# A change to a kernel

A Trainium2 kernel in Tile. Each change is traced through the code before it is run; then its result is given, and at the end why.

## The inputs

From the reference program:

~~~python
D_MODEL = 1024
BATCH = 1
SEQ = 512
DEPTH = 1
HEAD_DIM = 64
ROPE_DIM = HEAD_DIM // 4
ROPE_THETA = 500000.0
NORM_EPS = 1e-6
ATTN_SCALE = HEAD_DIM ** -0.5
NSA_HEADS = 8
NSA_GROUPS = 2
NSA_REP = NSA_HEADS // NSA_GROUPS
CMP_LEN = 32
CMP_STRIDE = 16
CMP_HIDDEN = 256
SEL_BLOCK = 64
SEL_TOPN = 8
WINDOW = 512
WIN_QBLOCK = 128
NSA_QCHUNK = 64
MOBA_HEADS = 8
MOBA_BLOCK = 256
MOBA_TOPK = 3
MOBA_QCHUNK = 16
PAD_MULT = 256
D_FF = ((-(-8 * D_MODEL // 3)) + 255) // 256 * 256
PLE_DIM = 256
IN_SPLITS = ((NSA_HEADS * HEAD_DIM,) + (NSA_GROUPS * HEAD_DIM,) * 6 + (3 * NSA_HEADS,)
             + (MOBA_HEADS * HEAD_DIM,) * 3 + (D_MODEL, D_MODEL))
IN_COLS = sum(IN_SPLITS)
IN_CUTS = tuple(int(c) for c in np.cumsum(IN_SPLITS)[:-1])
kernel_name = 'hybrid_nsa_moba_swiglu_ple'
_drawn_inputs = setup_inputs
def setup_inputs(seed: int = 0) -> dict:
    key = jax.random.key(seed)
    ks = jax.random.split(key, 25)
    def normal(k, shape, scale):
        return jax.random.normal(k, shape, jnp.float32) * scale
    def gain(k, n):
        return 1.0 + 0.1 * jax.random.normal(k, (DEPTH, n), jnp.float32)
    L, dh = DEPTH, HEAD_DIM
    nsa_w, moba_w = NSA_HEADS * dh, MOBA_HEADS * dh
    return {
        'x': normal(ks[0], (BATCH, SEQ, D_MODEL), 1.0),
        'p': normal(ks[1], (DEPTH, BATCH, SEQ, PLE_DIM), 1.0),
        'positions': jnp.tile(jnp.arange(SEQ, dtype=jnp.int32)[None, :], (BATCH, 1)),
        'g_mix': gain(ks[2], D_MODEL),
        'w_in': normal(ks[3], (L, D_MODEL, IN_COLS), D_MODEL ** -0.5),
        'nsa_q_gain': gain(ks[4], dh),
        'nsa_kc_gain': gain(ks[5], dh),
        'nsa_ks_gain': gain(ks[6], dh),
        'nsa_kw_gain': gain(ks[7], dh),
        'nsa_pe_k': normal(ks[8], (L, CMP_LEN, dh), 0.1),
        'nsa_pe_v': normal(ks[9], (L, CMP_LEN, dh), 0.1),
        'nsa_ck_w1': normal(ks[10], (L, CMP_LEN * dh, CMP_HIDDEN), (CMP_LEN * dh) ** -0.5),
        'nsa_ck_w2': normal(ks[11], (L, CMP_HIDDEN, dh), CMP_HIDDEN ** -0.5),
        'nsa_cv_w1': normal(ks[12], (L, CMP_LEN * dh, CMP_HIDDEN), (CMP_LEN * dh) ** -0.5),
        'nsa_cv_w2': normal(ks[13], (L, CMP_HIDDEN, dh), CMP_HIDDEN ** -0.5),
        'moba_q_gain': gain(ks[14], dh),
        'moba_k_gain': gain(ks[15], dh),
        'w_up_nsa': normal(ks[16], (L, nsa_w, D_MODEL), nsa_w ** -0.5),
        'w_up_moba': normal(ks[17], (L, moba_w, D_MODEL), moba_w ** -0.5),
        'w_out': normal(ks[18], (L, D_MODEL, D_MODEL), D_MODEL ** -0.5),
        'g_ffn': gain(ks[19], D_MODEL),
        'w_ffn_in': normal(ks[20], (L, D_MODEL, 2 * D_FF), D_MODEL ** -0.5),
        'w_ffn_out': normal(ks[21], (L, D_FF, D_MODEL), D_FF ** -0.5),
        'g_ple': gain(ks[22], D_MODEL),
        'w_ple_gate': normal(ks[23], (L, D_MODEL, D_MODEL), D_MODEL ** -0.5),
        'w_ple_proj': normal(ks[24], (L, PLE_DIM, D_MODEL), PLE_DIM ** -0.5),
    }
def setup_inputs(seed=0):
    import zlib
    import numpy as np
    out = dict(_drawn_inputs(seed))
    spreads = {}
    factors = {'nsa_q_gain': 7.878,
     'nsa_kc_gain': 8.0,
     'nsa_ks_gain': 8.0,
     'nsa_kw_gain': 8.0,
     'nsa_pe_k': 8.0,
     'nsa_pe_v': 4.021,
     'moba_q_gain': 7.311,
     'moba_k_gain': 7.804,
     'g_ple': 3.466}
    for name, (base, spread) in spreads.items():
        noise = np.random.default_rng([zlib.crc32(name.encode()), seed]).standard_normal(out[name].shape)
        drawn = base * np.exp(spread * noise) if base else spread * noise
        out[name] = __import__('jax').numpy.asarray(drawn.astype(out[name].dtype))
    for name, factor in factors.items():
        out[name] = (out[name] * factor).astype(out[name].dtype)
    return out
~~~

## The kernel

This version passes the check below.

~~~python
from contextlib import ExitStack
import numpy as np
import concourse.bass as bass
import concourse.tile as tile
from concourse import mybir
from concourse._compat import with_exitstack
from concourse.masks import make_identity
F32 = mybir.dt.float32
F32R = mybir.dt.float32r
I32 = mybir.dt.int32
AF = mybir.ActivationFunctionType
OP = mybir.AluOpType
AX = mybir.AxisListType
PSUM = bass.MemoryType.PSUM
S = 512
D = 1024
KT = D // 128
QT = S // 128
DH = 64
DFF = 2816
NF = DFF // 128
EPS = 1e-6
NCMP = 32
CH = 256
BIG = 1.0e30
INV_FREQ = [float.fromhex(v) for v in (
    "0x1.0000000000000p+0", "0x1.8d275e0000000p-3", "0x1.3411900000000p-5", "0x1.ddee9c0000000p-8",
    "0x1.72ba440000000p-10", "0x1.1f91f00000000p-12", "0x1.be21880000000p-15", "0x1.5a0f4e0000000p-17")]
TWO_PI_PARTS = (6.25, 0.033203125, -1.78813934326171875e-05, -2.0e-09)
def split_two_pi():
    from fractions import Fraction
    rest = Fraction(6283185307179586476925286766559, 10 ** 30)
    parts = []
    for _ in range(6):
        e = 0
        while rest * 2 ** e < 32:
            e += 1
        q = int(rest * 2 ** e)
        parts.append(float(Fraction(q, 2 ** e)))
        rest -= Fraction(q, 2 ** e)
    return parts
class Weights:
    def __init__(self, nc, pool, units):
        self.nc, self.pool, self.units = nc, pool, units
        self.raw, self.done = {}, {}
        self.n_raw = self.n_split = self.n_get = 0
        self.low_on_pool = False
    def load(self, upto):
        while self.n_raw < min(upto, len(self.units)):
            i = self.n_raw
            src, n = self.units[i][1], self.units[i][2]
            t = self.pool.tile([128, 1024], F32, name=f"wr{i}", tag="wr", bufs=3)
            for a, b in self.pieces(i, n):
                self.nc.sync.dma_start(t[:, a:b], src[:, a:b])
            self.raw[i] = t
            self.n_raw += 1
    def pieces(self, i, n):
        return [(0, n // 2), (n // 2, n)] if i == 0 else [(0, n)]
    def split(self, upto):
        while self.n_split < min(upto, len(self.units)):
            i = self.n_split
            self.load(i + 1)
            n = self.units[i][2]
            t = self.raw.pop(i)
            h = self.pool.tile([128, 1024], F32R, name=f"wh{i}", tag="wh", bufs=2)
            l = self.pool.tile([128, 1024], F32R, name=f"wl{i}", tag="wl", bufs=2)
            eng = self.nc.gpsimd if self.low_on_pool else self.nc.vector
            for a, b in self.pieces(i, n):
                self.nc.scalar.activation(h[:, a:b], t[:, a:b], AF.Copy)
                eng.tensor_sub(l[:, a:b], t[:, a:b], h[:, a:b].bitcast(F32))
            self.done[i] = (h, l)
            self.n_split += 1
    def ahead(self):
        self.split(self.n_get + 1)
    def get(self, key):
        i = self.n_get
        assert self.units[i][0] == key, (self.units[i][0], key)
        self.n_get += 1
        self.split(i + 2)
        self.load(i + 5)
        return self.done.pop(i)
def run(gen):
    for _ in gen:
        pass
def weave(main, side, ratio=1.0):
    acc, alive = 0.0, True
    for _ in main:
        acc += ratio
        while acc >= 1.0 and alive:
            acc -= 1.0
            try:
                next(side)
            except StopIteration:
                alive = False
        yield
    if alive:
        yield from side
def chain(*gens):
    for g in gens:
        yield from g
@with_exitstack
def hybrid_kernel(ctx: ExitStack, tc: tile.TileContext, a, out):
    nc = tc.nc
    cp = ctx.enter_context(tc.tile_pool(name="cp", bufs=1))
    big = ctx.enter_context(tc.tile_pool(name="big", bufs=18))
    wp = ctx.enter_context(tc.tile_pool(name="wp", bufs=3))
    pp = ctx.enter_context(tc.tile_pool(name="pp", bufs=2))
    sp = ctx.enter_context(tc.tile_pool(name="sp", bufs=5))
    ps = ctx.enter_context(tc.tile_pool(name="ps", bufs=1, space=PSUM))
    if MS is not None:
        ctx.enter_context(tc.manual_schedule(engines=MS))
    V, A, G, T = nc.vector, nc.scalar, nc.gpsimd, nc.tensor
    def t8(name, dt=F32R):
        return big.tile([128, 4, 512], dt, name=name, tag="t8")
    def t2(name, dt=F32):
        return sp.tile([128, 512], dt, name=name, tag="t2")
    def t5(name, dt=F32):
        return pp.tile([128, 1280], dt, name=name, tag="t5")
    def bank(name, tag="mm", dt=F32):
        return ps.tile([128, 512], dt, name=name, tag=tag, bufs=4 if tag == "mm" else 2)
    def small(name, shape, dt=F32, bufs=2):
        return sp.tile(shape, dt, name=name, tag=name.rstrip("0123456789_"), bufs=bufs)
    units = []
    for nm, n in (("qn", 1024),):
        units += [((nm, i), a[nm][i], n) for i in range(4)]
    units += [(("kvc", i), a["kvc"][i], 1024) for i in range(2)]
    units += [(("cb", i), a["cb"][i], 512) for i in range(4)]
    hw = [(("k1", i), a["k1"][i], 1024) for i in range(4)] + [(("v1", i), a["v1"][i], 1024) for i in range(4)]
    for i in range(4):
        units += [(("cc", i), a["cc"][i], 560)] + hw[2 * i:2 * i + 2]
    units += [(("ga", i), a["ga"][i], 1024) for i in range(16)]
    for nm in ("qm", "km", "vm"):
        units += [((nm, i), a[nm][i], 1024) for i in range(4)]
    for nm, c in (("un", 4), ("um", 4), ("wo", 8), ("fi", 44)):
        units += [((nm, i), a[nm][i], 1024) for i in range(c)]
    for o in range(8):
        for j in range(3):
            n = 1024 if j < 2 else 768
            units.append((("fo", o * 3 + j), a["fo"][o][:, j * 1024:j * 1024 + n], n))
    units += [(("pj", i), a["pj"][i], 1024) for i in range(2)]
    units += [(("pg", i), a["pg"][i], 1024) for i in range(8)]
    W = Weights(nc, wp, units)
    x_in = [t8(f"xin{i}", F32) for i in range(2)]
    warm = cp.tile([128, 1], F32, name="warm")
    V.memset(warm, 0.0)
    A.activation(warm, warm, AF.Sin)
    gv = cp.tile([128, 3, KT], F32, name="gv")
    nc.sync.dma_start(gv, a["gv"])
    pos_i = cp.tile([128, 5], I32, name="pos_i")
    xh = [t8(f"xh{i}") for i in range(2)]
    xl = [t8(f"xl{i}") for i in range(2)]
    def norm_split(src, gain, h, l):
        V.tensor_scalar(h, src, gain, None, op0=OP.mult)
        V.scalar_tensor_tensor(l, src, gain, h.bitcast(F32), op0=OP.mult, op1=OP.subtract)
    ssum = cp.tile([128, 512], F32, name="ssum")
    def add_square(src, first):
        if first:
            A.activation(ssum, src, AF.Square)
        else:
            q = t2("sqx")
            A.activation(q, src, AF.Square)
            G.tensor_tensor(ssum, ssum, q, op=OP.add)
    for kt in range(KT):
        src = x_in[kt // 4][:, kt % 4, :]
        nc.sync.dma_start(src, a["xT"][kt])
        if kt == 0:
            W.load(1)
        if kt == 2:
            nc.sync.dma_start(pos_i, a["pos"])
        if kt % 2 == 1:
            W.load(min(kt // 2 + 1, 3))
        norm_split(src, gv[:, 0, kt:kt + 1], xh[kt // 4][:, kt % 4, :], xl[kt // 4][:, kt % 4, :])
        if kt == 0:
            W.split(1)
        add_square(src, kt == 0)
    ident = cp.tile([128, 128], F32, name="ident")
    make_identity(nc, ident)
    identr = cp.tile([128, 128], F32R, name="identr")
    V.tensor_copy(identr, ident)
    ones = cp.tile([128, 128], F32, name="ones")
    V.memset(ones, 1.0)
    hg = cp.tile([128, 6, DH], F32, name="hg")
    nc.sync.dma_start(hg, a["hg"].rearrange("(o h) d -> o h d", o=1).broadcast_to([128, 6, DH]))
    pe = cp.tile([128, 2, 2, 16], F32, name="pe")
    nc.sync.dma_start(pe, a["pe"])
    G.tensor_scalar(hg[:, 0], hg[:, 0], -0.125, None, op0=OP.mult)
    G.tensor_scalar(hg[:, 4], hg[:, 4], -0.125, None, op0=OP.mult)
    big_mask = cp.tile([128, 512], F32, name="big_mask")
    G.memset(big_mask, 0.0)
    G.affine_select(big_mask[:, 384:512], big_mask[:, 384:512], pattern=[[-1, 128]], base=0,
                    channel_multiplier=1, compare_op=OP.is_ge, fill=BIG)
    cmp_one = cp.tile([128, QT, NCMP], F32, name="cmp_one")
    cmp_big = cp.tile([128, QT, NCMP], F32, name="cmp_big")
    G.memset(cmp_one, 1.0)
    G.memset(cmp_big, 0.0)
    for t, f in ((cmp_one, 0.0), (cmp_big, BIG)):
        G.affine_select(t, t, pattern=[[128, QT], [-16, NCMP]], base=-31, channel_multiplier=1,
                        compare_op=OP.is_ge, fill=f)
    cs2 = cp.tile([128, 5, 16], F32, name="cs2")
    sn2 = cp.tile([128, 5, 16], F32, name="sn2")
    def rope_tables():
        pf = small("rp_", [128, 5], bufs=1)
        V.tensor_copy(pf, pos_i)
        fr = small("rf_", [128, 8], bufs=1)
        for i, f in enumerate(INV_FREQ):
            V.memset(fr[:, i:i + 1], f)
        ang = small("ra_", [128, 5, 8], bufs=1)
        for i in range(5):
            V.tensor_scalar(ang[:, i, :], fr, pf[:, i:i + 1], None, op0=OP.mult)
        kk = small("rk_", [128, 5, 8], bufs=1)
        V.tensor_scalar(kk, ang, 1.0 / (2.0 * np.pi), 12582912.0, op0=OP.mult, op1=OP.add)
        V.tensor_scalar(kk, kk, -12582912.0, None, op0=OP.add)
        for part in split_two_pi():
            V.scalar_tensor_tensor(ang, kk, -part, ang, op0=OP.mult, op1=OP.add)
        pi = 3.1415925
        V.tensor_scalar(ang, ang, pi, -pi, op0=OP.min, op1=OP.max)
        ab = small("rb_", [128, 5, 8], bufs=1)
        V.scalar_tensor_tensor(ab, ang, -1.0, ang, op0=OP.mult, op1=OP.max)
        V.tensor_scalar(ab, ab, -1.0, float(np.pi / 2), op0=OP.mult, op1=OP.add)
        A.activation(sn2[:, :, 8:16], ang, AF.Sin)
        A.activation(cs2[:, :, 0:8], ab, AF.Sin)
        G.tensor_copy(cs2[:, :, 8:16], cs2[:, :, 0:8])
        G.tensor_scalar(sn2[:, :, 0:8], sn2[:, :, 8:16], -1.0, None, op0=OP.mult)
    rope_tables()
    def rms_stats(name, want_half=True):
        b = bank(name + "b", "s")
        for i in range(QT):
            T.matmul(b[:, i:i + 1], ssum[:, i * 128:(i + 1) * 128], ones[:, 0:1], start=True, stop=True)
        ms = small("ms_", [128, QT])
        V.tensor_scalar(ms, b[:, :QT], 1.0 / D, EPS, op0=OP.mult, op1=OP.add)
        rn = cp.tile([128, QT], F32, name=name + "rn")
        G.tensor_tensor(rn, ms, half_neg[:, :QT], op=OP.pow)
        rhn = cp.tile([128, QT], F32, name=name + "rh")
        V.tensor_scalar(rhn, rn, 0.5, None, op0=OP.mult)
        c = bank(name + "c", "s")
        dg = t2("dg")
        for i in range(QT):
            V.tensor_scalar(dg[:, i * 128:(i + 1) * 128], ident, rhn[:, i:i + 1], None, op0=OP.mult)
            T.matmul(c[:, i * 128:(i + 1) * 128], ones, dg[:, i * 128:(i + 1) * 128], start=True, stop=True)
        rb = cp.tile([128, 512], F32, name="rb", tag="rb", bufs=1)
        V.tensor_copy(rb, c)
        return rb, rn, rhn
    half_neg = cp.tile([128, 8], F32, name="half_neg")
    V.memset(half_neg, -0.5)
    def xk(kt):
        return xh[kt // 4][:, kt % 4, :], xl[kt // 4][:, kt % 4, :]
    def natural(nm, n, banks):
        for u in range(4):
            wh, wl = W.get((nm, u))
            for tt in range(QT):
                sl = slice(tt * 128, (tt + 1) * 128)
                for j in range(2):
                    kt = 2 * u + j
                    h, l = xk(kt)
                    mh, ml = wh[:, j * n:(j + 1) * n], wl[:, j * n:(j + 1) * n]
                    o = banks[tt][:, :n]
                    T.matmul(o, h[:, sl], mh, start=kt == 0, stop=False)
                    T.matmul(o, h[:, sl], ml, start=False, stop=False)
                    T.matmul(o, l[:, sl], mh, start=False, stop=kt == KT - 1)
                yield
    def tmm(o, wh, wl, j, h, l, start, stop):
        sl = slice(j * 128, (j + 1) * 128)
        T.matmul(o, wh[:, sl], h, start=start, stop=False)
        T.matmul(o, wh[:, sl], l, start=False, stop=False)
        T.matmul(o, wl[:, sl], h, start=False, stop=stop)
    def ttile(key, o, kts=KT):
        wh, wl = W.get(key)
        for kt in range(KT):
            h, l = xk(kt)
            tmm(o, wh, wl, kt, h, l, kt == 0, kt == KT - 1)
            yield
    def head_norm(items, nh, np_, gain):
        n = nh * DH
        p = slice(0, np_)
        v3 = lambda t: t.rearrange("p (h d) -> p h d", d=DH)
        es = []
        et = t8("et", F32) if len(items) > 1 else None
        for k, (src, ti, rn, r2, dst) in enumerate(items):
            e = (et[:, k, :] if et is not None else t2("e"))[p, :n]
            A.activation(e, src, AF.Square)
            ss = small("ss_", [128, 8], bufs=4)
            V.tensor_reduce(ss[p, :nh], v3(e), axis=AX.X, op=OP.add)
            V.tensor_scalar(ss[p, :nh], ss[p, :nh], r2, EPS, op0=OP.mult, op1=OP.add)
            f = small("hf_", [128, 8], bufs=4)
            G.tensor_tensor(f[p, :nh], ss[p, :nh], half_neg[p, :nh], op=OP.pow)
            if rn is not None:
                V.tensor_scalar(f[p, :nh], f[p, :nh], rn, None, op0=OP.mult)
            V.tensor_tensor(v3(e), v3(src), f[p, :nh].unsqueeze(2).to_broadcast([np_, nh, DH]), op=OP.mult)
            es.append(e)
        for e, (src, ti, rn, r2, dst) in zip(es, items):
            e3 = v3(e)
            V.tensor_tensor(e3, e3, gain[p].unsqueeze(1).to_broadcast([np_, nh, DH]), op=OP.mult)
            w = t2("rope")[p]
            ra = w[:, 0:nh * 16].rearrange("p (h d) -> p h d", d=16)
            rc = w[:, 128:128 + nh * 16].rearrange("p (h d) -> p h d", d=16)
            cs = cs2[p, ti].unsqueeze(1).to_broadcast([np_, nh, 16])
            s1 = sn2[p, ti, 0:8].unsqueeze(1).to_broadcast([np_, nh, 8])
            s2 = sn2[p, ti, 8:16].unsqueeze(1).to_broadcast([np_, nh, 8])
            G.tensor_tensor(ra, e3[:, :, 0:16], cs, op=OP.mult)
            G.tensor_tensor(rc[:, :, 0:8], e3[:, :, 8:16], s1, op=OP.mult)
            G.tensor_tensor(rc[:, :, 8:16], e3[:, :, 0:8], s2, op=OP.mult)
            G.tensor_tensor(e3[:, :, 0:16], ra, rc, op=OP.add)
            A.activation(dst[:, :, 0:DH], e3, AF.Copy)
            V.tensor_sub(dst[:, :, DH:128], e3, dst[:, :, 0:DH].bitcast(F32))
    def s3(t, nh, p=128):
        return t[:p, :nh * 128].rearrange("p (h d) -> p h d", d=128)
    def put_q(b, nh, dst):
        A.activation(dst, b[:, :nh * 128].bitcast(F32).rearrange("p (h t) -> p h t", h=nh), AF.Copy)
    def put_k(b, nh, dst1, dst2):
        v = b[:, :nh * 128].bitcast(F32).rearrange("p (h t) -> p h t", h=nh)
        V.tensor_copy(dst1, v)
        A.activation(dst2[0:64], v[64:128], AF.Copy)
        A.activation(dst2[64:128], v[0:64], AF.Copy)
    def transpose_heads(st, h0, nh, put, tag, *dst):
        b = bank("tb", tag, F32R)
        for i in range(nh):
            T.transpose(b[:, i * 128:(i + 1) * 128], st[:, (h0 + i) * 128:(h0 + i + 1) * 128], identr)
        put(b, nh, *dst)
    def put_v(src, rn, dst):
        v = src.rearrange("p (h d) -> p h d", d=DH)
        A.activation(dst[:, :, 0:DH], v, AF.Copy, scale=rn)
        V.scalar_tensor_tensor(dst[:, :, DH:128], v, rn, dst[:, :, 0:DH].bitcast(F32), op0=OP.mult, op1=OP.subtract)
    tts = lambda tt: slice(tt * 128, (tt + 1) * 128)
    def norm_heads(banks, gain):
        W.ahead()
        sts, items = [], []
        for tt in range(QT):
            if tt % 2 == 0:
                two = t8("hst").rearrange("p a b -> p (a b)")
            st = two[:, (tt % 2) * 1024:(tt % 2) * 1024 + 1024]
            items.append((banks[tt], tt, rn0[:, tt:tt + 1], r20[:, tt:tt + 1], s3(st, 8)))
            sts.append(st)
        head_norm(items, 8, 128, gain)
        return sts
    def q_heads(sts, dst, tag):
        for tt in range(QT):
            for i in range(2):
                transpose_heads(sts[tt], 4 * i, 4, put_q, tag, dst[i][:, :, tts(tt)])
                yield
    nb = [bank(f"qn{t}") for t in range(QT)]
    nat_q = natural("qn", 512, nb)
    for _ in range(12):
        next(nat_q)
    rb0, rn0, rhn0 = rms_stats("st0")
    r20 = cp.tile([128, QT], F32, name="r20")
    V.tensor_tensor(r20, rn0, rn0, op=OP.mult)
    V.tensor_scalar(r20, r20, 1.0 / DH, None, op0=OP.mult)
    run(nat_q)
    QN = [t8(f"QN{i}") for i in range(2)]
    side = q_heads(norm_heads(nb, hg[:, 0]), QN, "s")
    XX = {}
    def compress_in(i, nm):
        o = bank(nm + "T", "v")
        yield from ttile(("kvc", i), o)
        kt_ = t2("kct")
        V.scalar_tensor_tensor(kt_, o, 2.0, rb0, op0=OP.mult, op1=OP.mult)
        x32 = t5("x32")
        xv = x32[:, :1024].rearrange("p (j c) -> p j c", j=16)
        G.memset(xv[:, :, 31::32], 0.0)
        for g in range(2):
            gs = slice(64 * g, 64 * g + 64)
            kv = kt_[gs].rearrange("p (c j s) -> p s j c", s=2, j=8)
            for s in range(2):
                for hf in range(2):
                    eng = V if (g * 4 + s * 2 + hf) % 2 else G
                    eng.tensor_tensor(xv[64 * s:64 * s + 64, 8 * hf:8 * hf + 8, 32 * g:32 * g + 31],
                                      kv[:, s, :, hf:hf + 31],
                                      pe[gs, i, s, 8 * hf:8 * hf + 8].unsqueeze(2).to_broadcast([64, 8, 31]),
                                      op=OP.add)
        xx = t8(nm + "xx")
        xf = xx.rearrange("p a b -> p (a b)").rearrange("p (j e c) -> p j e c", j=16, e=2)
        A.activation(xf[:, :, 0, :], xv, AF.Copy)
        V.tensor_sub(xf[:, :, 1, :], xv, xf[:, :, 0, :].bitcast(F32))
        XX[nm] = xx
        yield
    yield_all = weave(chain(compress_in(0, "k"), compress_in(1, "v")), side, 0.8)
    run(yield_all)
    KN = [t8("KN1"), t8("KN2")]
    VN = t8("VN")
    gsig = cp.tile([128, QT, 24], F32, name="gsig")
    def kv_chunk(banks, i, gain):
        W.ahead()
        ks = t5("kst", F32R)
        items = []
        for tt in range(QT):
            b = banks[tt]
            items.append((b[:, 0:128], tt, rn0[:, tt:tt + 1], r20[:, tt:tt + 1],
                          s3(ks[:, tt * 256:(tt + 1) * 256], 2)))
            put_v(b[:, 128:256], rn0[:, tt:tt + 1],
                  VN[:, tt, :].rearrange("p (h d) -> p h d", d=128)[:, 2 * i:2 * i + 2, :])
            if i == 1:
                tg = small("tg_", [128, 24])
                A.activation(tg, b[:, 256:280], AF.Tanh, scale=rhn0[:, tt:tt + 1])
                V.tensor_scalar(gsig[:, tt, :], tg, 0.5, 0.5, op0=OP.mult, op1=OP.add)
        head_norm(items, 2, 128, gain)
        return ks
    def k_put(ks, i, tag):
        for tt in range(QT):
            st = ks[:, tt * 256:(tt + 1) * 256]
            transpose_heads(st, 0, 2, put_k, tag, KN[0][:, 2 * i:2 * i + 2, tts(tt)], KN[1][:, 2 * i:2 * i + 2, tts(tt)])
            yield
    nb = [bank(f"cb{t}") for t in range(QT)]
    run(natural("cb", 256, nb))
    side_b = k_put(kv_chunk(nb, 0, hg[:, 2]), 0, "mm")
    hid = {}
    def hidden(nm):
        xf = XX.pop(nm).rearrange("p a b -> p (a b)").rearrange("p (j c) -> p j c", j=16)
        o = bank(nm + "hid")
        for u in range(4):
            wh, wl = W.get((nm + "1", u))
            for j in range(4):
                T.matmul(o[:, :CH], xf[:, 4 * u + j], wh[:, j * CH:(j + 1) * CH], start=u + j == 0, stop=False)
                T.matmul(o[:, :CH], xf[:, 4 * u + j], wl[:, j * CH:(j + 1) * CH], start=False, stop=u * j == 9)
                if j % 2:
                    yield
        tmp = t2("htmp")
        A.activation(tmp[0:64, :CH], o[64:128, :CH], AF.Copy)
        z = t2("hz")
        V.tensor_tensor(z[0:64, :CH], o[0:64, :CH], tmp[0:64, :CH], op=OP.add)
        A.activation(tmp[0:64, :CH], z[0:64, :CH], AF.Tanh, scale=0.5)
        V.scalar_tensor_tensor(z[0:64, :CH], tmp[0:64, :CH], 1.0, z[0:64, :CH], op0=OP.add, op1=OP.mult)
        hid[nm] = z
    KC = cp.tile([128, 2, 64], F32R, name="KC")
    MI = t8("MI").rearrange("p a b -> p (a b)")
    VC = MI[:, 0:1024].rearrange("p (h d) -> p h d", d=128)
    w2h = MI[:, 1024:1280].rearrange("p (i m d) -> p i m d", i=2, m=2)
    w2l = MI[:, 1280:1536].rearrange("p (i m d) -> p i m d", i=2, m=2)
    w2r = t2("w2r")[:, :256].rearrange("p (i m d) -> p i m d", i=2, m=2)
    nc.sync.dma_start(w2r, a["w2"])
    A.activation(w2h, w2r, AF.Copy)
    V.tensor_sub(w2l, w2r, w2h.bitcast(F32))
    G.memset(VC.bitcast(F32), 0.0)
    def cmp_kv(i, nm):
        b = bank(nm + "t2")
        z = hid.pop(nm)
        for m in range(2):
            T.transpose(b[:, m * 64:(m + 1) * 64], z[0:64, m * 128:(m + 1) * 128], ident[0:64, 0:64])
        hs = MI[:, 1536 + 256 * i:1792 + 256 * i].rearrange("p (m e c) -> p m e c", m=2, e=2)
        bv = b[:, :128].rearrange("p (m c) -> p m c", m=2)
        A.activation(hs[:, :, 0, :], bv, AF.Copy, scale=0.5)
        V.scalar_tensor_tensor(hs[:, :, 1, :], bv, 0.5, hs[:, :, 0, :].bitcast(F32), op0=OP.mult, op1=OP.subtract)
        yield
        o = bank(nm + "o2")
        for m in range(2):
            st = hs[:, m].rearrange("p e c -> p (e c)")
            T.matmul(o[:, :DH], st, w2h[:, i, m], start=m == 0, stop=False)
            T.matmul(o[:, :DH], st, w2l[:, i, m], start=False, stop=m == 1)
        tmp = small("ct_", [64, DH])
        A.activation(tmp, o[64:128, :DH], AF.Copy)
        kc = small("kc_", [64, DH])
        V.tensor_tensor(kc, o[0:64, :DH], tmp, op=OP.add)
        yield
        if nm == "k":
            st = s3(t2("kcs", F32R), 1, 64)
            head_norm([(kc, 4, None, 1.0 / DH, st)], 1, 64, hg[:, 1])
            yield
            b = bank("kcT", "mm", F32R)
            T.transpose(b[:, 0:64], st[:, 0, :], identr[0:64, 0:64])
            v = b[:, 0:64].bitcast(F32)
            V.tensor_copy(KC[:, 0], v)
            A.activation(KC[0:64, 1], v[64:128], AF.Copy)
            A.activation(KC[64:128, 1], v[0:64], AF.Copy)
        else:
            st = t2("vcs", F32R)[0:64, 0:128]
            A.activation(st[:, 0:DH], kc, AF.Copy)
            V.tensor_sub(st[:, DH:128], kc, st[:, 0:DH].bitcast(F32))
            for h in range(8):
                g, hh = divmod(h, 4)
                A.activation(VC[32 * hh:32 * hh + 32, h, :], st[32 * g:32 * g + 32, :].bitcast(F32), AF.Copy)
        yield
    nb = [bank(f"cc{t}", "s" if t < 2 else "v") for t in range(QT)]
    nat = natural("cc", 280, nb)
    hid_g = chain(hidden("k"), hidden("v"))
    for u in range(4):
        for _ in range(4):
            next(nat)
            next(side_b, None)
            next(hid_g, None)
    run(chain(nat, hid_g))
    side_c = k_put(kv_chunk(nb, 1, hg[:, 3]), 1, "mm")
    GT = []
    def gates(i0, i1):
        for i in range(i0, i1):
            o = bank("ga")
            yield from ttile(("ga", i), o)
            z = t2("gz")
            V.tensor_tensor(z, o, rb0, op=OP.mult)
            if i % 4 == 0:
                GT.append(t8(f"GT{i}", F32))
            A.activation(GT[i // 4][:, i % 4, :], z, AF.Tanh)
    PCH = t8("PC")
    def cmp_scores():
        for qt in range(QT):
            b = bank("sc")
            for h in range(8):
                o = b[:, h * NCMP:(h + 1) * NCMP]
                g = h // 4
                q = QN[h // 4][:, h % 4, tts(qt)]
                T.matmul(o, q, KC[:, 0, g * NCMP:(g + 1) * NCMP], start=True, stop=False)
                T.matmul(o, q, KC[:, 1, g * NCMP:(g + 1) * NCMP], start=False, stop=True)
            d = t2("cd")
            dv = d[:, :256].rearrange("p (h c) -> p h c", h=8)
            V.tensor_tensor(dv, b[:, :256].rearrange("p (h c) -> p h c", h=8),
                            cmp_big[:, qt].unsqueeze(1).to_broadcast([128, 8, NCMP]), op=OP.add)
            m = small("cm_", [128, 8])
            V.tensor_reduce(m, dv, axis=AX.X, op=OP.min)
            V.tensor_tensor(dv, dv, m.unsqueeze(2).to_broadcast([128, 8, NCMP]), op=OP.subtract)
            A.activation(d[:, :256], d[:, :256], AF.Exp, scale=-1.0)
            G.tensor_tensor(dv, dv, cmp_one[:, qt].unsqueeze(1).to_broadcast([128, 8, NCMP]), op=OP.mult)
            s = small("cu_", [128, 8])
            V.tensor_reduce(s, dv, axis=AX.X, op=OP.add)
            V.tensor_scalar(s, s, 1e-30, None, op0=OP.max)
            V.reciprocal(s, s)
            V.tensor_tensor(s, s, gsig[:, qt, 0:24:3], op=OP.mult)
            V.tensor_tensor(dv, dv, s.unsqueeze(2).to_broadcast([128, 8, NCMP]), op=OP.mult)
            yield
            pt = bank("pc")
            for g in range(2):
                T.transpose(pt[:, g * 128:(g + 1) * 128], d[:, g * 128:(g + 1) * 128], ident)
            pv_ = pt[:, 0:256].rearrange("p (g t) -> p g t", g=2)
            A.activation(PCH[:, 0:2, tts(qt)], pv_, AF.Copy)
            V.tensor_sub(PCH[:, 2:4, tts(qt)], pv_, PCH[:, 0:2, tts(qt)].bitcast(F32))
            yield
    YN = {}
    def finish_head(pv, h, dst, ybuf):
        tmp = t2("yt")
        A.activation(tmp[0:64], pv[64:128], AF.Copy)
        if h % 2 == 0:
            ybuf[0] = t2("yf")
        y = ybuf[0]
        V.tensor_tensor(y[64 * (h % 2):64 * (h % 2) + 64], pv[0:64], tmp[0:64], op=OP.add)
        if h % 2:
            A.activation(dst[0][:, h // 2, :], y, AF.Copy)
            V.tensor_sub(dst[1][:, h // 2, :], y, dst[0][:, h // 2, :].bitcast(F32))
    P_OFF = [0, 128, 384, 768]
    def attention(jobs, Q, dst):
        prev = None
        ybuf = [None]
        pv = [None]
        def score(job, st, qt):
            n = 128 * (qt + 1)
            b = bank("sb", "s")
            q = Q[job["h"] // 4][:, job["h"] % 4, tts(qt)]
            T.matmul(b[:, :n], q, job["k1"][:, :n], start=True, stop=False)
            T.matmul(b[:, :n], q, job["k2"][:, :n], start=False, stop=True)
            p = st["p"][:, P_OFF[qt]:P_OFF[qt] + n]
            V.tensor_tensor_reduce(out=p, in0=b[:, :n], in1=big_mask[:, 512 - n:512], op0=OP.add, op1=OP.min,
                                   scale=1.0, scalar=3.0e38, accum_out=st["m"][:, qt:qt + 1])
            A.activation(p, p, AF.Exp, bias=st["m"][:, qt:qt + 1], scale=-1.0, accum_out=st["s"][:, qt:qt + 1])
        def normalize(job, st):
            s = st["s"]
            V.tensor_scalar(s, s, 1e-30, None, op0=OP.max)
            V.reciprocal(s, s)
            if job["gate"] is not None:
                V.tensor_tensor(s, s, job["gate"], op=OP.mult)
            for qt in range(QT):
                n = 128 * (qt + 1)
                p = st["p"][:, P_OFF[qt]:P_OFF[qt] + n]
                V.tensor_scalar(p, p, s[:, qt:qt + 1], None, op0=OP.mult)
        def turn(job, st, kb):
            b = bank("pt")
            for qt in range(kb, QT):
                T.transpose(b[:, tts(qt)], st["p"][:, P_OFF[qt] + kb * 128:P_OFF[qt] + kb * 128 + 128], ident)
            ph, pl = t2("ph", F32R), t2("pl", F32R)
            v = b[:, kb * 128:]
            A.activation(ph[:, kb * 128:], v, AF.Copy)
            V.tensor_sub(pl[:, kb * 128:], v, ph[:, kb * 128:].bitcast(F32))
            st["ph", kb], st["pl", kb] = ph, pl
        def apply(job, st, kb):
            if job["first"] and kb == 0:
                pv[0] = bank("pv", "v")
            o = pv[0][:, kb * 128:]
            T.matmul(o, job["v"](kb), st.pop(("ph", kb))[:, kb * 128:], start=job["first"] and kb == 0, stop=False)
            T.matmul(o, job["v"](kb), st.pop(("pl", kb))[:, kb * 128:], start=False,
                     stop=job["last"] and kb == QT - 1)
            if job["last"] and kb == QT - 2 and job["cmp"] is not None:
                vc, ph, pl = job["cmp"]
                T.matmul(pv[0], vc, ph, start=False, stop=False)
                T.matmul(pv[0], vc, pl, start=False, stop=False)
        for i in range(len(jobs) + 1):
            cur = None
            if i < len(jobs):
                cur = (jobs[i], {"p": t5("p"), "m": small("am_", [128, QT]), "s": small("as_", [128, QT])})
                score(*cur, 3)
                yield
                score(*cur, 2)
                yield
            if prev:
                turn(*prev, 0)
                yield
            if cur:
                score(*cur, 1)
                yield
            if prev:
                turn(*prev, 1)
                apply(*prev, 0)
                yield
            if cur:
                score(*cur, 0)
                normalize(*cur)
                yield
            if prev:
                turn(*prev, 2)
                apply(*prev, 1)
                yield
                turn(*prev, 3)
                apply(*prev, 2)
                yield
                apply(*prev, 3)
                if prev[0]["last"]:
                    finish_head(pv[0], prev[0]["h"], dst, ybuf)
                yield
            prev = cur
    jobs = []
    for h in range(8):
        g, hh = divmod(h, 4)
        for kind in range(2):
            kvh = 2 * kind + g
            jobs.append(dict(
                h=h, first=kind == 0, last=kind == 1, k1=KN[0][:, kvh, :], k2=KN[1][:, kvh, :],
                v=lambda kb, kvh=kvh: VN[:, kb, kvh * 128:(kvh + 1) * 128],
                gate=gsig[:, :, 3 * h + 1 + kind],
                cmp=(VC[:, h, :], PCH[:, g, :], PCH[:, 2 + g, :])))
    YN = [t8("YNh"), t8("YNl")]
    cmp_side = chain(side_c, weave(cmp_kv(0, "k"), cmp_kv(1, "v")), cmp_scores())
    W.low_on_pool = True
    run(weave(weave(attention(jobs, QN, YN), gates(0, 16), 0.9), cmp_side, 1.0))
    W.low_on_pool = False
    QM = [t8(f"QM{i}") for i in range(2)]
    def k_heads(sts):
        for tt in range(QT):
            for i in range(2):
                transpose_heads(sts[tt], 4 * i, 4, put_k, "s", KM[i][0][:, :, tts(tt)], KM[i][1][:, :, tts(tt)])
                yield
    nb = [bank(f"qm{t}") for t in range(QT)]
    run(natural("qm", 512, nb))
    side = q_heads(norm_heads(nb, hg[:, 4]), QM, "mm")
    nb = [bank(f"km{t}", "s" if t < 2 else "v") for t in range(QT)]
    run(weave(natural("km", 512, nb), side, 0.9))
    sts = norm_heads(nb, hg[:, 5])
    KM = [[t8(f"KM{i}{j}") for j in range(2)] for i in range(2)]
    side = k_heads(sts)
    nb = [bank(f"vm{t}") for t in range(QT)]
    run(weave(natural("vm", 512, nb), side, 0.9))
    VM = [t8(f"VM{i}") for i in range(2)]
    for tt in range(QT):
        for i in range(2):
            put_v(nb[tt][:, i * 256:(i + 1) * 256], rn0[:, tt:tt + 1],
                  VM[i][:, tt, :].rearrange("p (h d) -> p h d", d=128))
    jobs = []
    for h in range(8):
        i, hh = divmod(h, 4)
        jobs.append(dict(
            h=h, first=True, last=True, k1=KM[i][0][:, hh, :], k2=KM[i][1][:, hh, :],
            v=lambda kb, i=i, hh=hh: VM[i][:, kb, hh * 128:(hh + 1) * 128], gate=None, cmp=None))
    YM = [t8("YMh"), t8("YMl")]
    def up(nm, Y, done, kts=(0, 1, 2, 3)):
        for i in range(4):
            wh, wl = W.get((nm, i))
            for j in range(2):
                o = bank(nm + "o")
                for kt in range(4):
                    tmm(o, wh, wl, j * 4 + kt, Y[0][:, kt, :], Y[1][:, kt, :], kt == 0, kt == 3)
                    yield
                done(2 * i + j, o)
    def up_nsa_done(o, b):
        t = GT[o // 4][:, o % 4, :]
        V.scalar_tensor_tensor(t, t, 1.0, b, op0=OP.add, op1=OP.mult)
    W.low_on_pool = True
    run(weave(attention(jobs, QM, YM), up("un", YN, up_nsa_done), 0.42))
    W.low_on_pool = False
    MH = [t8(f"MH{i}") for i in range(2)]
    ML = [t8(f"ML{i}") for i in range(2)]
    def up_moba_done(o, b):
        ta = GT[o // 4][:, o % 4, :]
        tb = GT[2 + o // 4][:, o % 4, :]
        V.scalar_tensor_tensor(tb, tb, 1.0, b, op0=OP.add, op1=OP.mult)
        G.tensor_tensor(ta, ta, tb, op=OP.add)
        h, l = MH[o // 4][:, o % 4, :], ML[o // 4][:, o % 4, :]
        A.activation(h, ta, AF.Copy)
        V.tensor_sub(l, ta, h.bitcast(F32))
    run(up("um", YM, up_moba_done))
    X2 = [t8(f"X2{i}", F32) for i in range(2)]
    for i in range(2):
        nc.sync.dma_start(X2[i], a["xT"][4 * i:4 * i + 4].rearrange("k p t -> p k t"))
    xh = [t8(f"x2h{i}") for i in range(2)]
    xl = [t8(f"x2l{i}") for i in range(2)]
    def residual(o, b, scale, gi):
        t = X2[o // 4][:, o % 4, :]
        V.scalar_tensor_tensor(t, b, scale, t, op0=OP.mult, op1=OP.add)
        norm_split(t, gv[:, gi, o:o + 1], xh[o // 4][:, o % 4, :], xl[o // 4][:, o % 4, :])
        add_square(t, o == 0)
    mk = lambda kt: (MH[kt // 4][:, kt % 4, :], ML[kt // 4][:, kt % 4, :])
    w01 = [W.get(("wo", o)) for o in range(2)]
    b01 = [bank("wob") for o in range(2)]
    for kts in (range(6), range(6, 8)):
        for o in range(2):
            for kt in kts:
                tmm(b01[o], *w01[o], kt, *mk(kt), kt == 0, kt == 7)
    for o in range(2):
        residual(o, b01[o], 0.5, 1)
    for o in range(2, 8):
        wh, wl = W.get(("wo", o))
        b = bank("wob")
        for kt in range(8):
            tmm(b, wh, wl, kt, *mk(kt), kt == 0, kt == 7)
        residual(o, b, 0.5, 1)
    HH = [t8(f"HH{i}") for i in range(6)]
    HL = [t8(f"HL{i}") for i in range(6)]
    for m in range(NF):
        bg, bu = bank("fg"), bank("fu")
        if m == 0:
            w0 = W.get(("fi", 0))
            w1 = W.get(("fi", 1))
            for kt in range(7):
                tmm(bg, *w0, kt, *xk(kt), kt == 0, False)
            for kt in range(7):
                tmm(bu, *w1, kt, *xk(kt), kt == 0, False)
            tmm(bg, *w0, 7, *xk(7), False, True)
            tmm(bu, *w1, 7, *xk(7), False, True)
            rb1, _, _ = rms_stats("st1")
        else:
            for b, i in ((bg, 0), (bu, 1)):
                wh, wl = W.get(("fi", 2 * m + i))
                for kt in range(KT):
                    tmm(b, wh, wl, kt, *xk(kt), kt == 0, kt == KT - 1)
        zg, th, u = t2("zg"), t2("th"), t2("u")
        V.tensor_tensor(zg, bg, rb1, op=OP.mult)
        A.activation(th, zg, AF.Tanh)
        V.scalar_tensor_tensor(u, bu, 2.0, rb1, op0=OP.mult, op1=OP.mult)
        V.scalar_tensor_tensor(zg, th, 1.0, zg, op0=OP.add, op1=OP.mult)
        G.tensor_tensor(u, zg, u, op=OP.mult)
        h, l = HH[m // 4][:, m % 4, :], HL[m // 4][:, m % 4, :]
        A.activation(h, u, AF.Copy)
        V.tensor_sub(l, u, h.bitcast(F32))
    xh = [t8(f"x3h{i}") for i in range(2)]
    xl = [t8(f"x3l{i}") for i in range(2)]
    for o in range(8):
        b = bank("fob")
        for j in range(3):
            wh, wl = W.get(("fo", 3 * o + j))
            for k in range(8 if j < 2 else 6):
                kt = 8 * j + k
                tmm(b, wh, wl, k, HH[kt // 4][:, kt % 4, :], HL[kt // 4][:, kt % 4, :], kt == 0, kt == NF - 1)
        residual(o, b, 1.0, 2)
    pin = t5("pin")[:, :1024]
    nc.sync.dma_start(pin.rearrange("p (k t) -> p k t", k=2), a["pT"].rearrange("k p t -> p k t"))
    PI = t8("PI")
    A.activation(PI[:, 0:2, :], pin.rearrange("p (k t) -> p k t", k=2), AF.Copy)
    V.tensor_sub(PI[:, 2:4, :], pin.rearrange("p (k t) -> p k t", k=2), PI[:, 0:2, :].bitcast(F32))
    PP = [t8(f"PP{i}", F32) for i in range(2)]
    for i in range(2):
        wh, wl = W.get(("pj", i))
        for j in range(4):
            b = bank("pjb")
            for kt in range(2):
                tmm(b, wh, wl, 2 * j + kt, PI[:, kt, :], PI[:, 2 + kt, :], kt == 0, kt == 1)
            A.activation(PP[i][:, j, :], b, AF.Copy)
    rb2, _, _ = rms_stats("st2")
    for o in range(8):
        wh, wl = W.get(("pg", o))
        b = bank("pgb")
        for kt in range(KT):
            tmm(b, wh, wl, kt, *xk(kt), kt == 0, kt == KT - 1)
        z = t2("pz")
        V.tensor_tensor(z, b, rb2, op=OP.mult)
        A.activation(z, z, AF.Tanh)
        V.scalar_tensor_tensor(z, z, 1.0, PP[o // 4][:, o % 4, :], op0=OP.add, op1=OP.mult)
        y = t2("po")
        V.scalar_tensor_tensor(y, z, 0.5, X2[o // 4][:, o % 4, :], op0=OP.mult, op1=OP.add)
        nc.sync.dma_start(out[o], y)
MS = None
def layout(i):
    f = lambda t: np.ascontiguousarray(t)
    c = f
    def nat(w):
        n = w.shape[1]
        return f(w.reshape(4, 2, 128, n).transpose(0, 2, 1, 3).reshape(4, 128, 2 * n))
    def tra(w):
        k, m = w.shape
        return f(w.reshape(k // 128, 128, m // 128, 128).transpose(2, 1, 0, 3).reshape(m // 128, 128, k))
    def grp(t, n):
        m, p, k = t.shape
        return f(t.reshape(m // n, n, p, k).transpose(0, 2, 1, 3).reshape(m // n, p, n * k))
    w = i["w_in"][0]
    g0 = 1304 + 1536
    fi = tra(i["w_ffn_in"][0])
    pos = i["positions"][0]
    cend = np.minimum(np.arange(NCMP) * 16 + 31, S - 1)
    pos5 = np.concatenate([pos.reshape(QT, 128).T, np.tile(pos[cend], 4)[:, None]], axis=1)
    def pet(p):
        t = p[0].reshape(16, 2, DH).transpose(2, 1, 0)
        return np.concatenate([t, t], axis=0)
    return dict(
        xT=f(i["x"][0].T.reshape(KT, 128, S)),
        pT=f(i["p"][0, 0].T.reshape(2, 128, S)),
        pos=f(pos5),
        gv=f(np.stack([i[n][0].reshape(KT, 128).T for n in ("g_mix", "g_ffn", "g_ple")], axis=1)),
        hg=f(np.concatenate([i[n] for n in ("nsa_q_gain", "nsa_kc_gain", "nsa_ks_gain", "nsa_kw_gain",
                                            "moba_q_gain", "moba_k_gain")], axis=0)),
        pe=f(np.stack([pet(i["nsa_pe_k"]), pet(i["nsa_pe_v"])], axis=1)),
        qn=nat(w[:, 0:512]),
        kvc=tra(w[:, 512:768]),
        cb=nat(w[:, 768:1024]),
        cc=nat(w[:, 1024:1304]),
        qm=nat(w[:, 1304:1816]),
        km=nat(w[:, 1816:2328]),
        vm=nat(w[:, 2328:2840]),
        ga=tra(w[:, g0:g0 + 2048]),
        k1=f(i["nsa_ck_w1"][0].reshape(4, 4, 128, CH).transpose(0, 2, 1, 3).reshape(4, 128, 4 * CH)),
        v1=f(i["nsa_cv_w1"][0].reshape(4, 4, 128, CH).transpose(0, 2, 1, 3).reshape(4, 128, 4 * CH)),
        w2=f(np.stack([i[n][0].reshape(2, 128, DH) for n in ("nsa_ck_w2", "nsa_cv_w2")]).transpose(2, 0, 1, 3)),
        un=grp(tra(i["w_up_nsa"][0]), 2),
        um=grp(tra(i["w_up_moba"][0]), 2),
        wo=tra(i["w_out"][0]),
        fi=f(fi.reshape(2, NF, 128, D).transpose(1, 0, 2, 3).reshape(2 * NF, 128, D)),
        fo=tra(i["w_ffn_out"][0]),
        pj=grp(tra(i["w_ple_proj"][0]), 4),
        pg=tra(i["w_ple_gate"][0]),
    )
def kernel(**inputs):
    import concourse.bacc as bacc
    from concourse.bass_utils import run_bass_kernel_spmd
    arrays = layout({k: np.asarray(v) for k, v in inputs.items()})
    nc = bacc.Bacc("TRN2", target_bir_lowering=False, num_devices=1)
    args = {k: nc.dram_tensor(k, v.shape, mybir.dt.from_np(v.dtype), kind="ExternalInput").ap()
            for k, v in arrays.items()}
    out = nc.dram_tensor("out", (KT, 128, S), F32, kind="ExternalOutput").ap()
    with tile.TileContext(nc) as tc:
        hybrid_kernel(tc, args, out)
    r = run_bass_kernel_spmd(nc, [arrays], core_ids=[0])
    y = r.results[0]["out"].reshape(D, S).T
    return np.ascontiguousarray(y).reshape(1, S, D)
~~~

## The check

Each version is built for the chip and then run in the instruction-level simulator with its race detector on. The run must end, and the outputs must be finite and agree with the reference within bounds. A version can fail by a data race, a semaphore race, a deadlock, NaN or inf, wrong values, a read of memory that it has not written, or a refusal by the build. The simulator fills memory that was never written with NaN and refuses most reads of bytes that still belong to an earlier tile. Tile gives a tile its slot at its first write; tiles of one tag take their slots in the order in which the code first writes them, while other ready work may be reordered; a deadlock over slots is found when the kernel is built. The race detector takes semaphore waits and drains, with what follows from them, as order. Queue order serves between TensorE's matmuls and transposes, except in the row-tile case below; on another engine it does not order a compute instruction's write after an earlier compute instruction's read, whatever the distance. It also counts as data races, when nothing orders them, two engines on one PSUM bank and 32-partition quadrant, reads included; two matmuls from different row tiles of one tiling mode into one bank and quadrant; and two Pool instructions in which different Q7 cores both read or both write the same 16 partitions, the cores being counted from each operand's start partition. A wait on an engine's compute instruction covers its earlier compute instructions. Most reads of SBUF or PSUM bytes last written under another tensor's name are refused, padding included.

## Change 1, to the kernel above

~~~diff
--- before.py
+++ after.py
@@ -95,6 +95,10 @@
         yield
     if alive:
         yield from side
+def delay(gen, n):
+    for _ in range(n):
+        yield
+    yield from gen
 def chain(*gens):
     for g in gens:
         yield from g
@@ -373,8 +377,7 @@
         V.tensor_sub(xf[:, :, 1, :], xv, xf[:, :, 0, :].bitcast(F32))
         XX[nm] = xx
         yield
-    yield_all = weave(chain(compress_in(0, "k"), compress_in(1, "v")), side, 0.8)
-    run(yield_all)
+    run(chain(compress_in(0, "k"), compress_in(1, "v")))
     KN = [t8("KN1"), t8("KN2")]
     VN = t8("VN")
     gsig = cp.tile([128, QT, 24], F32, name="gsig")
@@ -400,7 +403,7 @@
             transpose_heads(st, 0, 2, put_k, tag, KN[0][:, 2 * i:2 * i + 2, tts(tt)], KN[1][:, 2 * i:2 * i + 2, tts(tt)])
             yield
     nb = [bank(f"cb{t}") for t in range(QT)]
-    run(natural("cb", 256, nb))
+    run(weave(natural("cb", 256, nb), delay(side, 2), 1.0))
     side_b = k_put(kv_chunk(nb, 0, hg[:, 2]), 0, "mm")
     hid = {}
     def hidden(nm):
@@ -474,7 +477,8 @@
     for u in range(4):
         for _ in range(4):
             next(nat)
-            next(side_b, None)
+            if u > 1:
+                next(side_b, None)
             next(hid_g, None)
     run(chain(nat, hid_g))
     side_c = k_put(kv_chunk(nb, 1, hg[:, 3]), 1, "mm")
@@ -622,9 +626,10 @@
                 gate=gsig[:, :, 3 * h + 1 + kind],
                 cmp=(VC[:, h, :], PCH[:, g, :], PCH[:, 2 + g, :])))
     YN = [t8("YNh"), t8("YNl")]
-    cmp_side = chain(side_c, weave(cmp_kv(0, "k"), cmp_kv(1, "v")), cmp_scores())
+    cmp_side = chain(weave(cmp_kv(0, "k"), cmp_kv(1, "v")), cmp_scores())
     W.low_on_pool = True
-    run(weave(weave(attention(jobs, QN, YN), gates(0, 16), 0.9), cmp_side, 1.0))
+    run(weave(gates(0, 1), delay(side_c, 4)))
+    run(weave(weave(attention(jobs, QN, YN), gates(1, 16), 0.85), cmp_side, 0.6))
     W.low_on_pool = False
     QM = [t8(f"QM{i}") for i in range(2)]
     def k_heads(sts):
@@ -636,12 +641,12 @@
     run(natural("qm", 512, nb))
     side = q_heads(norm_heads(nb, hg[:, 4]), QM, "mm")
     nb = [bank(f"km{t}", "s" if t < 2 else "v") for t in range(QT)]
-    run(weave(natural("km", 512, nb), side, 0.9))
+    run(weave(natural("km", 512, nb), delay(side, 8)))
     sts = norm_heads(nb, hg[:, 5])
     KM = [[t8(f"KM{i}{j}") for j in range(2)] for i in range(2)]
     side = k_heads(sts)
     nb = [bank(f"vm{t}") for t in range(QT)]
-    run(weave(natural("vm", 512, nb), side, 0.9))
+    run(weave(natural("vm", 512, nb), delay(side, 8)))
     VM = [t8(f"VM{i}") for i in range(2)]
     for tt in range(QT):
         for i in range(2):
~~~

### Trace

1. Hunks in order.
   - New `delay(gen, n)`: n bare yields, then `gen`. It touches no buffer.
   - Compress phase: `side` (the q heads, PSUM tag "s", tiles `QN`, `hst`) is no longer woven with `compress_in` (tag "v", `t5`, `kxx`/`vxx`).
   - "cb" phase: `side` is woven there behind 2 empty trips. The `nb` banks are tag "mm".
   - "cc" phase: `side_b` (tag "mm", `KN[..][:, 0:2]`) starts at u=2.
   - Attention: `side_c` (`KN[..][:, 2:4]`) leaves `cmp_side` and runs with `gates(0, 1)`. Gates 1..15 are woven at 0.85, and `cmp_side` at 0.6 instead of 1.0.
   - "km" and "vm": the sides start after 8 trips at ratio 1.0.

2. Compress and "cb". Are the q heads finished before tag "s" is taken by `cc0`/`cc1`? `natural` yields 4*4 = 16 times. `side` has 8 yields after 2 empty ones, so its work items run on trips 3..10, and trip 11 ends it. `cc` banks are requested later. "cb" holds four "mm" banks, while `q_heads` uses the two "s" banks, free once `st0b` and `st0c` are read. For `t8` in this phase: xh/xl 4, `hst` 2, `kxx`/`vxx` 2 and `QN` 2 make 10 of 18. Nothing here runs out.

3. "cc". `side_b` yields 4 times. At u=2 the four `next` calls emit all four `transpose_heads`, and u=3 ends it. The "mm" tag holds one `hid` bank, a second at the crossover, and the rotating `tb`, within 4. `kst` is read before `kv_chunk(nb, 1, ...)` takes its own `t5`. Both calls use `next(side_b, None)`, so exhaustion is harmless.

4. `run(weave(gates(0, 1), delay(side_c, 4)))`. `gates(0, 1)` yields 8 times. Trips 1..4 are empty for the side and trips 5..8 emit its four pieces, after which `yield from side` ends it. So `KN[..][:, 2:4]` is complete before `attention`. Is `GT[0]` there for `gates(1, 16)`? At i=0, `GT.append` runs and i=1..3 use `GT[0]`; 4, 8 and 12 append again. The key order ga0, ga1, ... matches `units`, which satisfies the assert in `get`.

5. Attention against `cmp_side`: who writes `PCH` before its first read? The read is in `apply`: `if job["last"] and kb == QT - 2 and job["cmp"] is not None`, then `T.matmul(pv[0], vc, ph, ...)` with `ph = PCH[:, g, :]`, all 512 columns. Yields of `attention` are counted next.
   - i=0 (no prev): scores 3, 2, 1, 0 are yields 1..4.
   - i=1 (prev = job 0, `last` False): 9 yields, 5..13.
   - i=2 (prev = job 1, `last` True): score 3 is 14, score 2 is 15, turn 0 is 16, score 1 is 17, turn 1 with apply 0 is 18, score 0 is 19, turn 2 with apply 1 is 20, turn 3 with `apply(*prev, 2)` is 21.
   The first `PCH` read is therefore emitted in attention step 21. The inner weave yields once per attention step, whatever 0.85 does to the gates.

6. Items of `cmp_side`. `cmp_kv(0, "k")` yields 4 times and `cmp_kv(1, "v")` 3, so their weave gives 4 items. `cmp_scores` gives 2 per qt, items 5..12. Item 12 is the second half of qt=3, with `A.activation(PCH[:, 0:2, tts(qt)], ...)` and the `PCH[:, 2:4, ...]` subtraction for columns 384..511. So 12 items are needed after at most 20 attention steps. Exact arithmetic gives 0.6*20 = 12, just enough. Does `acc >= 1.0` hold in double precision?

7. Unit 2^-53: 1.0 is 9007199254740992 and 0.6 is R = 5404319552844595 (rounded down from ...595.2). Values from 1 to 2 keep even units only.
   - t=1: ...4595, no item.
   - t=2: 2R = 10808639105689190, item 1, rest 1801439850948198.
   - t=3: 7205759403792793, no item.
   - t=4: 12610078956637388, item 2, rest 3602879701896396.
   - t=5: 9007199254740991, one unit below 1.0, so no item.
   - t=6: 14411518807585586, item 3, rest 5404319552844594.
   - t=7: ...9189 ties to ...9188, item 4, rest 1801439850948196.
   - t=9: item 5, rest 3602879701896394.
   - t=10: 9007199254740989, no item.
   - t=11: item 6, rest 5404319552844592.
   - t=12: 10808639105689187 ties to ...9188, item 7, rest 1801439850948196, the same as at t=7.
   The state now repeats every 5 steps: t=14 item 8, t=15 none, t=16 item 9, t=17 item 10, t=19 item 11, t=20 at 9007199254740989 none, t=21 item 12.

8. The side item of trip 21 is taken inside `for _ in main`, after main has produced step 21. So attention step 21 emits the two `PCH` matmuls for head 0 (`PCH[:, 0, :]` and `PCH[:, 2, :]`) when only items 1..11 exist. Columns 384..511 of `PCH` have no writer yet; item 11 only computes qt=3's `d`. Tile builds dependencies from the traced order, so the later write becomes a write after this read and cannot supply it. At the old ratio 1.0 with `side_c` in front, 16 items were complete after step 16.
   `VC` and `KC` come from items 1..4, and are written by then.

9. "km" and "vm". Each delayed side emits its 8 pieces on trips 9..16 and is drained by `yield from side`. "km" uses "s"/"v" with the side on "mm", and "vm" the reverse. Peak `t8` in "vm" is xh/xl 4, `GT` 4, `YN` 2, `QM` 2, `KM` 4 and `hst` 2 = 18 of 18; `VM` is first written after xh/xl and `hst` have had their last reads. It fits.

10. Weighing. The phase moves in steps 2, 3, 4 and 9 close on their drains and bank tags. The `cmp_side` ratio leaves the last `PCH` quarter unwritten at its first read, on every schedule since trace order fixes it. The forecast is a read of never-written bytes, or stale bytes of the slot's previous tile, met in head 0's second job.

Verdict before the run: it reads memory that it has not written, or goes out of bounds (chance of passing: 4 in 100).

### Result

The version read memory that it had not written, or went out of bounds.

~~~text
RuntimeError: Attempt to read data for sbuf tensor PC_1142 (id: 183) accessed memory that's potentially conflicting with
  - et_368 (line 118, id: 67)
~~~

## Trying a fix

Steps 5 to 8 hold this fault: `PC_1142` is `PCH`, whose last quarter lacks item 12 when attention step 21 reads it. `et_368` is likely the earlier `t8` tenant whose bytes remain there. The cure is twelve items by trip 20, through an exact ratio.

~~~diff
--- before.py
+++ after.py
@@ -630,5 +630,5 @@
     W.low_on_pool = True
     run(weave(gates(0, 1), delay(side_c, 4)))
-    run(weave(weave(attention(jobs, QN, YN), gates(1, 16), 0.85), cmp_side, 0.6))
+    run(weave(weave(attention(jobs, QN, YN), gates(1, 16), 0.85), cmp_side, 0.625))
     W.low_on_pool = False
     QM = [t8(f"QM{i}") for i in range(2)]
~~~

0.625 is exact in binary: 20 trips accumulate 12.5, so item 12 comes on trip 20, before step 21 reads `PCH`. Step 20 is the tightest point for tag "t2": `d` plus two `ph` and two `pl` make exactly 5 of 5. The long-lived `yf` starts only on step 22. Tag "mm" holds one `ga` bank plus transient ones. A miscount there, or a fault hidden later in "km" or "vm", where "t8" reaches 18 of 18, remains the risk. Chance of passing: 91 in 100.

The patched version passed the check.

The run confirms that twelve items by trip 20 suffice in the simulator; the patched version was not run on a chip. The patch cures the fault and gives up only part of the thinner spread of `cmp_side`; the margin is one attention step. "Step 20 is the tightest point" is not the whole count: step 9 also holds 5 of 5, with item 5's `d`, two `ph` and two `pl`. No other printed ratio has such a deadline.

## Why change 1 failed

The deciding rule is Tile's, which builds dependencies from the traced order of accesses: a read traced before its write does not wait for it. Before the change, ratio 1.0 gave all 16 items, `side_c` included, after trip 16, five steps ahead of the first `PCH` read.

A chip would be harmed too (not run): the matmuls would take stale bytes for queries 384..511 of head 0.

The trace in hindsight. The forecast was right and by the real cause. Steps 5 to 8 decided it, and their counts hold, the rounding at trips 5, 10, 15 and 20 and the 16 old items included. One step is inexact. Step 3 says "Both calls use `next(side_b, None)`", but only one does; the other is `next(hid_g, None)`, whose default makes exhaustion harmless too. The "10 of 18" of step 2 stands in traced order: `norm_heads` runs when `side` is made, so the last read of its `et` is traced before `kxx`, `vxx` and `QN` are written. The patched version, which differs only in the ratio, also shows the moved sides of steps 2, 3, 4 and 9 passing the check together. No step rested on left-out lines.

To carry over. When a change alters an interleaving ratio between generators that share a tile, count the producer items emitted before the consumer's first read of the bytes that they write, with the accumulator in real floating point when the exact count only just suffices.
